# A change to a kernel

A Trainium2 kernel in raw Bass. Each change is traced through the code before it is run; then its result is given, and at the end why.

## The inputs

From the reference program:

~~~python
D_MODEL = 1024
BATCH = 1
SEQ = 512
DEPTH = 2
MIX_WIDTH = D_MODEL
ATTN_WIDTH = MIX_WIDTH // 2
POOL_WIDTH = MIX_WIDTH - ATTN_WIDTH
HEAD_DIM = 64
N_HEADS = ATTN_WIDTH // HEAD_DIM
N_KV_HEADS = 2
GROUP = N_HEADS // N_KV_HEADS
KV_WIDTH = N_KV_HEADS * HEAD_DIM
WINDOW = 128
BLOCK = 128
ROT_DIM = HEAD_DIM // 4
ROPE_THETA = 500000.0
POOL_WINDOWS = (2, 4, 8, 16)
N_POOL_GROUPS = len(POOL_WINDOWS)
POOL_GROUP_WIDTH = POOL_WIDTH // N_POOL_GROUPS
IN_WIDTH = ATTN_WIDTH + 2 * KV_WIDTH + POOL_WIDTH
D_FF = ((int(np.ceil(8 * D_MODEL / 3)) + 255) // 256) * 256
N_MOD = 6
EPS = 1e-6
NEG_INF = -1e30
DEPTH_2 = 1
HG_HEADS = 8
HG_DK = 128
HG_DV = D_MODEL // HG_HEADS
HG_DIM_K = HG_HEADS * HG_DK
HG_DIM_V = HG_HEADS * HG_DV
RET_HEADS = 4
RET_DK = 256
RET_DV = 256
RET_DIM_K = RET_HEADS * RET_DK
RET_DIM_V = RET_HEADS * RET_DV
ROPE_BASE = 10000.0
MAX_POS_OFFSET = 4096
CHUNK = 64
N_GROUPS = 4
EXPERTS_PER_GROUP = 8
N_EXPERTS = N_GROUPS * EXPERTS_PER_GROUP
def setup_inputs(seed=0):
    out = dict(first_inputs(seed))
    for name, value in second_inputs(seed + 1).items():
        if name != "x":
            out[name + "_2"] = value
    return out
def setup_inputs(seed=0):
    import zlib
    import numpy as np
    out = dict(_drawn_inputs(seed))
    spreads = {}
    factors = {'sinks': 2.987, 'b_group_2': 4.411, 'b_router_2': 2.768}
    for name, (base, spread) in spreads.items():
        noise = np.random.default_rng([zlib.crc32(name.encode()), seed]).standard_normal(out[name].shape)
        drawn = base * np.exp(spread * noise) if base else spread * noise
        out[name] = __import__('jax').numpy.asarray(drawn.astype(out[name].dtype))
    for name, factor in factors.items():
        out[name] = (out[name] * factor).astype(out[name].dtype)
    return out
~~~

## The kernel

This version passes the check below. Parts that the changes do not touch are left out, as marked.

~~~python
from contextlib import ExitStack
import concourse.bass as bass
import concourse.mybir as mybir
import numpy as np
from concourse.alu_op_type import AluOpType as ALU
F32 = mybir.dt.float32
I32 = mybir.dt.int32
F32R = mybir.dt.float32r
ACT = mybir.ActivationFunctionType
AXX = mybir.AxisListType.X
P = 128
D = 1024
KD = D // P
S = 512
T = S // P
LAYERS = 2
# ... lines 17 to 26 left out
RING = 4
# ... lines 28 to 38 left out
MOD_GROUPS = [(PRE_MIX, 0)]
# ... lines 40 to 45 left out
        for g, (_, at) in enumerate(MOD_GROUPS):
# ... lines 47 to 55 left out
RH, RDK = 4, 256
LEVELS = 7
ALPHA = 2.0 ** 0.25
RMS_EPS, LN_EPS = 1e-6, 1e-5
COL_Q, COL_F, COL_FB, COL_V, COL_G = 0, 1024, 2048, 3072, 4096
COL_RQ, COL_RK, COL_RV, COL_RG, COL_GA, COL_GB = 5120, 6144, 7168, 8192, 9216, 10240
GROUPS, PER_GROUP, EXPERTS, DE = 4, 8, 32, 512
NL = GROUPS + EXPERTS
CAP = 64
MAX_EXTRA = 16
SLOTS = 3
FIXED, WIDE = 3, 4
ORDER = [0, 1, 2, 3, 7, 8, 4, 9, 10, 5, 11, 12, 6, *range(13, EXPERTS - 1)]
BLOCKS = [(q, b) for q, p in enumerate(ORDER) for b in range(2 if FIXED <= p < FIXED + WIDE else 1)]
STATIC = len(BLOCKS)
LAST_BLOCK = {q: j for j, (q, _) in enumerate(BLOCKS)}
LOOP_SLOT = (EXPERTS - 1) % SLOTS
# ... lines 73 to 80 stand in the diff
C2 = float(np.float32(np.round((TWO_PI - C1) * 2.0**20) / 2.0**20))
C3 = float(np.float32(TWO_PI - C1 - C2))
ROUND = 1.5 * 2.0**23
def unit_freed(n):
# ... lines 85 to 92 left out
        return "mlp_lo", MLP_PIECES * l + 4 * (j + 1)
# ... lines 94 to 99 stand in the diff
    def link(self, ins):
        ins.then_inc(self.sem, 1)
        self.n += 1
        return ins
    def settle(self):
        self.eng.wait_ge(self.sem, self.n)
def shape_constants():
# ... lines 107 to 130 left out
    half = RDK // 2
    inv = 1.0 / (np.float32(10000.0) ** np.linspace(0.0, 1.0, half, dtype=np.float32))
    c["inv2"] = inv.astype(np.float32).reshape(P, 1)
    gamma = 1.0 - 2.0 ** (-5.0 - np.arange(RH, dtype=np.float64))
# ... lines 135 to 141 stand in the diff
def laid_out(inputs):
    columns = lambda a: a.reshape(LAYERS, KD, P).transpose(2, 0, 1)
    rows = lambda *parts: np.repeat(np.concatenate(parts, 1).reshape(LAYERS, 4, 512), 32, 1)
# ... lines 145 to 151 left out
def build(nc, A, K, out, stop=None):
    with ExitStack() as ctx:
        sems = {}
        def sem(name):
            if name not in sems:
                sems[name] = ctx.enter_context(nc.semaphore(name))
            return sems[name]
        arena_size = 53200
        arena_at = (nc.sbuf_base + 31) // 32 * 32
        arena = ctx.enter_context(nc.sbuf_tensor("arena", [P, arena_size], F32))
        top = [0]
        def view(memory, at, shape):
            names = "abcd"[:len(shape)]
            return memory[:, at:at + int(np.prod(shape))].rearrange(
                f"p ({' '.join(names)}) -> p {' '.join(names)}", **dict(zip(names[1:], shape[1:])))
# ... lines 167 to 172 left out
        def take(*shape):
            at = top[0]
            top[0] += int(np.prod(shape))
            assert top[0] <= arena_size, top[0]
            return view(arena, at, shape)
# ... lines 178 to 184 left out
        psum = ctx.enter_context(nc.psum_tensor("psum", [P, 8, 512], F32))
# ... lines 186 to 195 left out
        half = take(1)
        lnv, rstd = take(T), take(T)
# ... lines 198 to 257 left out
        ones = take(P)
# ... lines 259 to 296 left out
        gsig_at = top[0]
# ... lines 298 to 302 left out
        ln_g, ln_b = ln_gb[:, :, 0], ln_gb[:, :, 1]
# ... lines 304 to 307 left out
        logits = take(T, NL)
        iota = take(P)
        before = take(P)
        oh_g, gexp = take(T, GROUPS), take(T, GROUPS)
        picked = take(T, GROUPS, PER_GROUP)
# ... lines 313 to 319 stand in the diff
        steps = take(7)
        key_bias, key, place, blocks_e, wide_e, limit_e = (take(EXPERTS) for _ in range(6))
        pairs = take(EXPERTS, EXPERTS)
# ... lines 323 to 330 stand in the diff
        w2_high_at = top[0]
# ... lines 332 to 363 left out
        w13 = [[view(arena, at, (KD, DE)) for at in pair] for pair in W13_AT]
        w2s = [view(arena, at, (DE // P, D)) for at in W2_AT]
# ... lines 366 to 369 left out
        xrow = view(arena, gsig_at, (2, 512))
        ysb = view(arena, ln1_at, (2, 512))
        xsT = view(arena, ln1_at + 2 * 512, (2, KD // 2, 2 * CAP))
# ... lines 373 to 381 stand in the diff
        for n, (kind, l, j) in enumerate(UNITS):
            twice = kind == "gu" or kind == "mod" and MOD_GROUPS[l][0] == GATES
            arrivals[n % RING] += 32 if twice else 16
            loaded_at.append(arrivals[n % RING])
# ... lines 386 to 398 stand in the diff
            sp.dma_start(ccol, A["c"].rearrange("b (p k) -> p (b k)", p=P)).then_inc(sem("c_in"), 16)
            sp.dma_start(ident, K["ident"]).then_inc(sem("ident_in"), 16)
            def load(n):
                kind, l, j = UNITS[n]
                if n >= RING:
                    name, count = unit_freed(n - RING)
                    sp.wait_ge(sem(name), count)
                slot, done = ring[n % RING], ready[n % RING]
                if kind == "mod":
                    what, at = MOD_GROUPS[l]
                    w = A["ada_w"][at].rearrange("(p k) n -> p k n", p=P)[:, 2 * j:2 * j + 2]
                    dst = slot.rearrange("p (k n) -> p k n", k=2)
                    if what == GATES:
                        for a, c in enumerate((2 * D, 5 * D)):
                            sp.dma_start(dst[:, :, a * D:(a + 1) * D], w[:, :, c:c + D]).then_inc(done, 16)
# ... lines 414 to 455 left out
                hg_units(h, h % 2, ((sem("hgp_mm"), 5 * (h - 2) + 3), (sem("hgp_mm"), 5 * (h - 2) + 5)))
# ... lines 457 to 460 left out
                    waits = (sem("hgp_mm"), f + 3), (sem("hgp_mm"), f + 5)
# ... lines 462 to 485 left out
            def expert_up(e, pair, waits):
                for a, name in enumerate(("w1_2", "w3_2")):
                    sp.wait_ge(*waits[a])
                    sp.dma_start(w13[pair][a].rearrange("p (h c) n -> p h c n", h=2),
                                 A[name][0, e].rearrange("(h p c) n -> p h c n", h=2, p=P)
                                 ).then_inc(sem(f"up{pair}_loaded"), 16)
            def expert_down(e, slot, wait):
                sp.wait_ge(*wait)
                sp.dma_start(w2s[slot], A["w2_2"][0, e].rearrange("(k p) n -> p k n", p=P)
                             ).then_inc(sem(f"down{slot}_loaded"), 16)
# ... lines 496 to 500 left out
            down_first = (merged, mixed, mixed)
# ... lines 502 to 508 stand in the diff
                expert_down(e, q % SLOTS, (sem("y_mm"), freed))
# ... lines 510 to 519 stand in the diff
            if p < GU_PIECES:
# ... lines 521 to 526 left out
        def _(pool):
# ... lines 528 to 578 left out
            with nc.allow_non_contiguous_dma("small loads"):
                for dst, src in (
# ... lines 581 to 583 left out
                        (lb, A["hg_lb_logits_2"][0].rearrange("(h p) -> p h", p=P)),
                        (one_lb, A["hg_lb_logits_2"][1].rearrange("(h p) -> p h", p=P)),
# ... lines 586 to 597 stand in the diff
                    pool.wait_ge(sem("rsc_ready"), 4 * (r - 1))
                pool.dma_start(strip[:, r % 2], K["decay"][r]).then_inc(sem(f"strip{r % 2}_in"), 16)
            pool.wait_ge(sem("merge_mm"), 32)
            for dst, name in ((ln_g[:, 0], "ln1_g_2"), (ln_b[:, 0], "ln1_b_2")):
                pool.dma_start(dst, A[name][0].partition_broadcast(P)).then_inc(sem("ln0_in"), 16)
            for dst, src in ((wr[:, :, 0:GROUPS], A["w_group_2"][0].rearrange("(k p) n -> p k n", p=P)),
# ... lines 604 to 610 stand in the diff
                pool.dma_start(dst, A[name][0].partition_broadcast(P)).then_inc(sem("ln1_in"), 16)
            def ln_root(i, count):
                pool.wait_ge(sem("ln_stats"), count)
# ... lines 614 to 669 stand in the diff
# ... lines 670 to 899 left out
                features_times(what, hg_piece(b, what), slice(0, P)).then_inc(sem("hgp_mm"), 1)
# ... lines 901 to 1070 left out
            def x1_features(i):
                pe.wait_ge(sem("x1_ready"), i + 1)
# ... lines 1073 to 1075 left out
                    m = nc.tensor.transpose(psum[:, 4 + k // 4, (k % 4) * P:(k % 4 + 1) * P], x[:, i, k * P:(k + 1) * P], ident)
# ... lines 1077 to 1087 stand in the diff
                elif i == 0:
# ... lines 1089 to 1105 left out
                    x1_features(i - 1)
# ... lines 1107 to 1120 stand in the diff
                    pe.wait_ge(sem("xs_ready"), j + (1 - lag))
# ... lines 1122 to 1133 stand in the diff
                m.then_inc(sem("h_mm"), 1)
            def block_gated(j, par, lag, frees=False):
                pe.wait_ge(sem("mg_ready"), j + 1)
                if lag:
                    pe.wait_ge(sem("mgT_ready"), j + (1 - lag))
                for c in range(2):
                    m = nc.tensor.transpose(psum[:, 4 + par, c * P:(c + 1) * P], mg[:, par, c * P:(c + 1) * P], ident)
# ... lines 1141 to 1176 stand in the diff
        def _(act):
# ... lines 1178 to 1188 left out
            def pre_square(n, i):
                act.wait_ge(sem("x_ready" if n else f"x{i}_in"), T * (n - 1) + i + 1 if n else 16)
# ... lines 1191 to 1195 left out
            def to_hT(n, i):
# ... lines 1197 to 1200 left out
                for k in range(KD) if which else range(KD // 2):
# ... lines 1202 to 1204 left out
                    m = nc.scalar.activation(dst[:, i * P:(i + 1) * P], psum[:, b + k // 4, (k % 4) * P:(k % 4 + 1) * P],
                                             ACT.Identity, bias=mod_col[:, l, which, 0, k:k + 1],
                                             scale=mod_col[:, l, which, 1, k:k + 1])
# ... lines 1208 to 1322 left out
                    act.wait_ge(sem("hgp_mm"), 5 * (h - 1) + c + 1)
# ... lines 1324 to 1334 left out
                    act.wait_ge(sem("hgp_mm"), 5 * (HG - 1) + 2 * u + 2)
# ... lines 1336 to 1379 left out
                act.wait_ge(sem("hgp_mm"), 5 * h + (a + 1))
# ... lines 1381 to 1387 left out
                act.wait_ge(sem("hgp_mm"), 5 * h + 5)
# ... lines 1389 to 1530 left out
                merged_split(k)
# ... lines 1532 to 1538 stand in the diff
                    m.then_inc(sem("xT_ready"), 1) if q else C.link(m)
# ... lines 1540 to 1542 left out
            nc.scalar.activation(r4[3], r4[2], ACT.Exp).then_inc(sem("act_consts"), 1)
            def block_silu(j, par, lag):
                act.wait_ge(sem("h_mm"), j + 1)
                if lag:
                    act.wait_ge(sem("mg_ready"), j + (1 - lag))
                nc.scalar.activation(gated[:, par], psum[:, 2 + par, 0:HALF], ACT.Silu).then_inc(sem("silu_ready"), 1)
            def block_xs(j, par, lag):
                act.wait_ge(sem("xs_mm"), j + 1)
                if lag:
                    act.wait_ge(sem("h_mm"), j + (1 - lag))
                nc.scalar.activation(xsT[:, par].rearrange("p k t -> p (k t)"), bank(par), ACT.Copy
                                     ).then_inc(sem("xs_ready"), 1)
            def block_y(j, par, stored):
                act.wait_ge(sem("y_mm"), j + 1)
                if stored is not None:
                    act.wait_ge(sem(f"y{par}_stored"), stored)
                nc.scalar.activation(ysb[:, par], bank(6 + par), ACT.Copy).then_inc(sem("y_taken"), 1)
            block_xs(0, 0, 0)
            for j in range(STATIC):
# ... lines 1562 to 1578 stand in the diff
            v = nc.vector
# ... lines 1580 to 1582 left out
            v.tensor_copy(crep, csil.rearrange("p (k a) -> p k a", a=1).to_broadcast([P, KD, 32])).then_inc(sem("dve_consts"), 1)
# ... lines 1584 to 1601 left out
            def columns(g, b, at):
# ... lines 1603 to 1606 left out
                shift, scale = (mod_col[:, l, what, a].rearrange("p (j r) -> p j r", j=2) for a in range(2))
# ... lines 1608 to 2072 left out
            def norm_stats(i):
                for c in range(2):
                    C.link(v.bn_stats(bn[:, i, c], x[:, i, 512 * c:512 * c + 512]))
                C.settle()
            def layer_norm(i, n, count, done):
                v.bn_aggr(mv[:, i], bn[:, i]).then_inc(sem("ln_stats"), 1)
                dve.wait_ge(sem("ln_stats"), count)
                dve.wait_ge(sem(f"ln{n}_in"), 32)
                C.link(v.scalar_tensor_tensor(out=x[:, i], in0=x[:, i], scalar=mv[:, i, 0:1], in1=ln_g[:, n],
                                              op0=ALU.subtract, op1=ALU.mult))
                C.settle()
                dve.wait_ge(sem("ln_rstd"), count)
                v.scalar_tensor_tensor(out=x[:, i], in0=x[:, i], scalar=rstd[:, i:i + 1], in1=ln_b[:, n],
                                       op0=ALU.mult, op1=ALU.add).then_inc(done, 1)
# ... lines 2087 to 2094 left out
                layer_norm(i, 0, i + 1, sem("x1_ready"))
# ... lines 2096 to 2099 left out
            def over_tiles(a, n):
                return a.rearrange("p (a n) -> p a n", a=1).to_broadcast([P, T, n])
            def first_max(onehot, vals, vmax, n, tmp, least):
# ... lines 2103 to 2109 left out
                C.link(v.tensor_reduce(least, tmp, AXX, ALU.min))
# ... lines 2111 to 2118 stand in the diff
            gmax, least, e_diff, e_exp, e1, e2 = r4
            first_max(oh_g, lgr, gmax, GROUPS, gexp, least)
            v.tensor_tensor(gexp, lgr, last(gmax, GROUPS), ALU.subtract).then_inc(sem("dve_consts"), 1)
# ... lines 2122 to 2132 left out
            v.tensor_tensor(e_diff, e2, e1, ALU.subtract).then_inc(sem("dve_consts"), 1)
            for k in range(2):
                for i in range(T):
                    og = oh_g[:, i].rearrange("p (g a) -> p g a", a=1).to_broadcast([P, GROUPS, PER_GROUP])
# ... lines 2137 to 2143 stand in the diff
            C.link(v.tensor_scalar(e1, e_exp, 1.0, None, ALU.add))
# ... lines 2145 to 2151 left out
            C.settle()
# ... lines 2153 to 2160 stand in the diff
            C.link(v.tensor_tensor(cmp_steps, bc(cnt.rearrange("p (e a) -> p e a", a=1), EXPERTS, 7),
# ... lines 2162 to 2180 left out
# ... lines 2181 to 2186 stand in the diff
# ... lines 2187 to 2192 left out
            C.link(v.tensor_tensor(ge, ge, over_tiles(over_e, EXPERTS), ALU.mult))
# ... lines 2194 to 2208 stand in the diff
            C.link(v.tensor_scalar(table_f[:, TAB_TURNS:], ends[:, EXPERTS - 1:EXPERTS], 1.0, None, ALU.add))
# ... lines 2210 to 2218 left out
            C.link(v.tensor_reduce(at_extra, cmp_ends, AXX, ALU.add))
# ... lines 2220 to 2226 stand in the diff
                    dve.wait_ge(sem("mgT_mm"), j + (1 - lag))
                v.tensor_tensor(mg[:, par], gated[:, par], psum[:, 2 + par, HALF:2 * HALF], ALU.mult
                                ).then_inc(sem("mg_ready"), 1)
            def block_mgT(j, par, lag):
                dve.wait_ge(sem("mgT_mm"), j + 1)
                if lag:
                    dve.wait_ge(sem("y_mm"), j + (1 - lag))
                v.tensor_copy(mgT[:, par].rearrange("p c t -> p (c t)"), psum[:, 4 + par, 0:2 * P]
                              ).then_inc(sem("mgT_ready"), 1)
# ... lines 2236 to 2256 stand in the diff
    nc = _bacc.Bacc("TRN2", target_bir_lowering=False, num_devices=1)
    arrays, A, K = {}, {}, {}
    for name, a in inputs.items():
        a = np.ascontiguousarray(a)
        arrays["in_" + name] = a
        A[name] = nc.dram_tensor("in_" + name, a.shape, mybir.dt.from_np(a.dtype), kind="ExternalInput").ap()
    for name, a in {**shape_constants(), **laid_out(inputs)}.items():
        arrays["const_" + name] = a
        K[name] = nc.dram_tensor("const_" + name, a.shape, F32, kind="ExternalInput").ap()
# ... lines 2266 to 2269 left out
~~~

## The check

Each version is built for the chip and then run in the instruction-level simulator with its race detector on. The run must end, and the outputs must be finite and agree with the reference within bounds. A version can fail by a data race, a semaphore race, a deadlock, NaN or inf, wrong values, a read of memory that it has not written, or a refusal by the build. The simulator fills memory that was never written with NaN and refuses most reads of bytes that still belong to an earlier tile.

## Change 1, to the kernel above

~~~diff
--- before.py
+++ after.py
@@ -73,8 +73,7 @@
 LOOP_FREES = EXPERTS - 1 - SLOTS
 LOOP_PAR, LOOP_USES = STATIC % 2, STATIC // 2
 MAX_BLOCKS = STATIC + MAX_EXTRA
-ROW_BLOCKS = MAX_BLOCKS + 1 + (MAX_BLOCKS + 1) % 2
-Y_BLOCKS = MAX_BLOCKS + MAX_BLOCKS % 2
+ROW_BLOCKS = MAX_BLOCKS + 1
 HALF = DE // 2
 TWO_PI = 2.0 * np.pi
 C1 = 6.28125
@@ -94,6 +93,9 @@
     k0, nk = DOWN_UNITS[j]
     return "mlp_lo", MLP_PIECES * l + GU_PIECES + k0 + nk
 PIECE = 1024
+WEIGHED, SQUARED, NORMED = (1, 2, 4, 7), (3, 6, 9, 11), (5, 8, 10, 12)
+ONEHOTS, RANKS, AT, ENTRIES, X_LIST, Y_LIST, TABLE = 1, 2, 3, 4, 6, 7, 8
+MEAN, SCALED = (1, 2, 3, 5), (4, 6, 7, 8)
 class Chain:
     def __init__(self, eng, sem):
         self.eng, self.sem, self.n = eng, sem, 0
@@ -135,7 +137,8 @@
     dist = np.abs(np.arange(S + 3 * P)[None, :] - 3 * P - np.arange(P)[:, None])
     strip = gamma[:, None, None] ** dist[None] * np.where(dist == 0, 2.0, 1.0) * RDK ** -0.5
     c["iota"] = np.tile(np.arange(P, dtype=np.float32), (P, 1))
-    c["zeros"] = np.zeros((P, D), np.float32)
+    p, n = np.arange(P)[:, None], np.arange(2 * T)[None, :]
+    c["entries"] = np.concatenate([4 * S - 2 * (P * n + p), 4 * S + (p >= CAP)], 1).astype(np.float32)
     c["before"] = (np.arange(P)[:, None] < np.arange(P)[None, :]).astype(np.float32)
     c["decay"] = strip.astype(np.float32)
     return c
@@ -313,7 +316,7 @@
         es, t8 = take(T, PER_GROUP), take(T, PER_GROUP)
         oh_e = take(2, T, PER_GROUP)
         m_k = take(2, T, EXPERTS)
-        m_sum = take(T, EXPERTS)
+        m_sum = take(T + 1, EXPERTS)
         rank = take(T, EXPERTS)
         ge = take(T, EXPERTS)
         cnt, extra, ends, base_e, over_e = (take(EXPERTS) for _ in range(5))
@@ -323,8 +326,21 @@
         cmp_steps = pairs.rearrange("p a b -> p (a b)")[:, 0:EXPERTS * 7].rearrange("p (e m) -> p e m", m=7)
         cmp_ends = pairs[:, 0:MAX_EXTRA]
         r4 = [take(T) for _ in range(6)]
+        x2_sum, minus_mean, ssq2, shift2 = r4[:4]
         wts = take(2, T)
-        slot_f, slot_i = take(2, T), take(2, T)
+        slot_f, slot_at, slot_block = take(2 * T), take(2 * T), take(2 * T)
+        flat_pairs = pairs.rearrange("p a b -> p (a b)")
+        slot_k = [flat_pairs[:, T * EXPERTS * k:T * EXPERTS * (k + 1)].rearrange("p (t e) -> p t e", t=T) for k in range(2)]
+        rank_at = view(arena, gsig_at, (T, EXPERTS))
+        at_k = view(arena, gsig_at + T * EXPERTS, (2 * T, EXPERTS))
+        at_onehot = view(arena, gsig_at + 2 * 512, (2 * T, CAP))
+        block_entry = view(arena, gsig_at + 2 * 512 + 2 * T * CAP, (2 * T, ROW_BLOCKS))
+        entries = take(2 * T + 1)
+        flat_logits = logits.rearrange("p t n -> p (t n)")
+        block_starts = picked.rearrange("p t g e -> p (t g e)")[:, 0:ROW_BLOCKS]
+        entry_f, entry_over = flat_logits[:, 0:ROW_BLOCKS], flat_logits[:, ROW_BLOCKS:2 * ROW_BLOCKS]
+        x_list, y_list = before[:, 0:ROW_BLOCKS].bitcast(I32), before[:, ROW_BLOCKS:2 * ROW_BLOCKS].bitcast(I32)
+        x_now, y_now = take(1).bitcast(I32), take(1).bitcast(I32)
         TAB_LOOP, TAB_TURNS = EXPERTS - 1, EXPERTS + MAX_EXTRA
         table_f, table_i = take(TAB_TURNS + 1), take(TAB_TURNS + 1)
         align()
@@ -373,9 +389,9 @@
         gated, mg = view(arena, masks_at, (2, HALF)), view(arena, masks_at + 2 * HALF, (2, HALF))
         mgT = view(arena, rope2_at, (2, 2, P))
         yg = [[ring[k][:, i * D:(i + 1) * D] for i in range(T)] for k in range(2)]
-        x_sorted = nc.dram_tensor("x_sorted", (ROW_BLOCKS * CAP, D), F32).ap()
+        x1_rows = nc.dram_tensor("x1_rows", (2 * S, 512), F32).ap()
         x_saved = nc.dram_tensor("x_saved", (S, D), F32).ap()
-        y_dram = nc.dram_tensor("y_blocks", (Y_BLOCKS * CAP, D), F32).ap()
+        y_rows = nc.dram_tensor("y_rows", (4 * S, 512), F32).ap()
         ang2, sin_arg, cos_arg, ang2_tmp, pos2_f, pos2_i = (o_hgT[:, a] for a in range(6))
         ready = [sem(f"slot{i}_loaded") for i in range(RING)]
         arrivals, loaded_at = [0] * RING, []
@@ -386,13 +402,10 @@
         def x_done(l, which, i):
             return T * (2 * l + which) + i + 1
         def rows_of(j):
-            if not isinstance(j, int):
-                return bass.ds(j * CAP, CAP)
-            r = j
-            if j < STATIC:
-                q, b = BLOCKS[j]
-                r = ORDER[q] + min(max(ORDER[q] - FIXED, 0), WIDE) + b
-            return slice(r * CAP, (r + 1) * CAP)
+            if j >= STATIC:
+                return j
+            q, b = BLOCKS[j]
+            return ORDER[q] + min(max(ORDER[q] - FIXED, 0), WIDE) + b
         block = ctx.enter_context(nc.Block())
         @block.sync
         def _(sp):
@@ -502,7 +515,7 @@
             for e in range(FIXED):
                 expert_up(e, e, up_first[e])
                 expert_down(e, e, down_first[e])
-            sp.wait_ge(sem("table_ready"), 1)
+            sp.wait_ge(sem("routing_dve"), TABLE)
             for q in range(FIXED, EXPERTS - 1):
                 e, freed = expert_at(ORDER[q]), LAST_BLOCK[q - SLOTS] + 1
                 expert_up(e, q % SLOTS, ((sem("h_mm"), freed),) * 2)
@@ -510,10 +523,25 @@
             turns = sp.value_load(table_i[0:1, TAB_TURNS:TAB_TURNS + 1].bitcast(I32), min_val=1, max_val=MAX_EXTRA)
             with sp.Fori(0, turns) as i:
                 e = sp.value_load(table_i[0:1, bass.ds(TAB_LOOP + i, 1)].bitcast(I32), min_val=0, max_val=EXPERTS - 1)
-                expert_up(e, LOOP_SLOT, ((sem("up_free"), i + 1),) * 2)
-                expert_down(e, LOOP_SLOT, (sem("down_free"), i + 1))
+                sp.wait_ge(sem("up_free"), i + 1)
+                for h in range(2):
+                    for a, name in enumerate(("w1_2", "w3_2")):
+                        src = A[name][0, e].rearrange("(h p c) n -> p h c n", h=2, p=P)
+                        sp.dma_start(w13[LOOP_SLOT][a].rearrange("p (h c) n -> p h c n", h=2)[:, h],
+                                     src[:, h]).then_inc(sem(f"up{LOOP_SLOT}_loaded"), 16)
+                sp.wait_ge(sem("down_free"), i + 1)
+                src = A["w2_2"][0, e].rearrange("(k p) n -> p k n", p=P)
+                for h in range(2):
+                    sp.dma_start(w2s[LOOP_SLOT][:, 2 * h:2 * h + 2], src[:, 2 * h:2 * h + 2]
+                                 ).then_inc(sem(f"down{LOOP_SLOT}_loaded"), 16)
+            sp.wait_ge(sem(f"y{1 - LOOP_PAR}_stored"), 16 * ((STATIC + 1) // 2))
+            sp.wait_ge(sem(f"y{LOOP_PAR}_stored"), turns * 16 + 16 * LOOP_USES)
+            y_tokens = y_rows.rearrange("(t h) n -> t (h n)", h=2)
             for i in range(T):
-                sp.wait_ge(sem("x2_ready"), i + 1)
+                for k in range(2):
+                    sp.dma_start(yg[k][i], y_tokens[k * S + i * P:k * S + (i + 1) * P, :]).then_inc(sem(f"rows{i}_in"), 16)
+            for i in range(T):
+                sp.wait_ge(sem("x2_pool" if i < 2 else "x2_dve"), i % 2 + 1)
                 sp.dma_start(out[0, i * P:(i + 1) * P, :], x[:, i]).then_inc(sem("out_done"), 16)
             sp.wait_ge(sem("out_done"), 16 * T)
         def mlp_raw(l, p):
@@ -586,12 +614,6 @@
                         (hg_g, A["hg_norm_g_2"][0].rearrange("(h p) -> p h", p=P)),
                         (ret_g, A["ret_norm_g_2"][0].rearrange("(h p) -> p h", p=P))):
                     pool.dma_start(dst, src).then_inc(sem("const_in"), 16)
-            for n in range(ROW_BLOCKS * CAP // P):
-                if n % 5 == 0:
-                    pool.wait_ge(sem("hgp_mm"), n + 15)
-                pool.dma_start(x_sorted[n * P:(n + 1) * P, :], K["zeros"]).then_inc(sem("zeros_out"), 16)
-            for n in range(STATIC * CAP // P, Y_BLOCKS * CAP // P):
-                pool.dma_start(y_dram[n * P:(n + 1) * P, :], K["zeros"]).then_inc(sem("y_zeros_out"), 16)
             pool.wait_ge(sem("hg_out"), HG + 1)
             for r in range(RH):
                 if r >= 2:
@@ -604,7 +626,7 @@
                              (wr[:, :, GROUPS:NL], A["w_router_2"][0].rearrange("(k p) n -> p k n", p=P)),
                              (bias_r[:, 0:GROUPS], A["b_group_2"][0].partition_broadcast(P)),
                              (bias_r[:, GROUPS:NL], A["b_router_2"][0].partition_broadcast(P)),
-                             (iota, K["iota"]), (before, K["before"])):
+                             (iota, K["iota"]), (before, K["before"]), (entries, K["entries"])):
                 with nc.allow_non_contiguous_dma("small loads"):
                     pool.dma_start(dst, src).then_inc(sem("route_in"), 16)
             for dst, name in ((ln_g[:, 1], "ln2_g_2"), (ln_b[:, 1], "ln2_b_2")):
@@ -614,56 +636,87 @@
                 C.link(g.tensor_scalar(lnv[:, i:i + 1], mv[:, i, 1:2], 1.0, LN_EPS, ALU.mult, ALU.add))
                 C.settle()
                 g.tensor_tensor(rstd[:, i:i + 1], lnv[:, i:i + 1], half, ALU.pow).then_inc(sem("ln_rstd"), 1)
+            def keep_x1(i):
+                pool.wait_ge(sem("x1_ready"), i + 1)
+                pool.dma_start(x1_rows.rearrange("(t h) n -> t h n", h=2)[i * P:(i + 1) * P],
+                               x[:, i].rearrange("p (h n) -> p h n", h=2)).then_inc(sem("x1_kept"), 16)
             for i in range(T):
                 ln_root(i, i + 1)
-            pool.wait_ge(sem("slots_ready"), 1)
-            pool.wait_ge(sem("x1_ready"), T)
-            pool.wait_ge(sem("zeros_out"), 16 * (ROW_BLOCKS * CAP // P))
-            pool.wait_ge(sem("y_zeros_out"), 16 * (Y_BLOCKS * CAP // P - STATIC * CAP // P))
-            for i in range(T):
-                for k in range(2):
-                    pool.indirect_dma_start(
-                        out=x_sorted, out_offset=bass.IndirectOffsetOnAxis(ap=slot_i[:, k, i:i + 1].bitcast(I32), axis=0),
-                        in_=x[:, i], in_offset=None,
-                        bounds_check=ROW_BLOCKS * CAP - 1, oob_is_err=False).then_inc(sem("rows_out"), 16)
-            pool.wait_ge(sem("rows_out"), 2 * T * 16)
-            def block_rows(j, par):
-                for half in range(2):
-                    pool.dma_start(xrow[CAP * half:CAP * half + CAP, par], x_sorted[rows_of(j), 512 * half:512 * half + 512]
-                                   ).then_inc(sem(f"xrow{par}_in"), 16)
-            def store_block(j, par):
-                pool.wait_ge(sem("y_taken"), j + 1)
-                pool.sem_inc(sem("store_order"), 1)
-                for half in range(2):
-                    pool.dma_start(y_dram[rows_of(j), 512 * half:512 * half + 512], ysb[CAP * half:CAP * half + CAP, par]
-                                   ).then_inc(sem(f"y{par}_stored"), 16)
-            block_rows(0, 0)
-            block_rows(1, 1)
+                if i:
+                    keep_x1(i - 1)
+            keep_x1(T - 1)
+            pool.wait_ge(sem("routing_dve"), RANKS)
+            pool.wait_ge(sem("routing_dve"), ONEHOTS)
+            C.link(g.tensor_scalar(rank_at, rank, 1.0 / CAP, 0.5 / CAP - 0.5, ALU.mult, ALU.add))
+            C.settle()
+            C.link(g.tensor_scalar(rank_at, rank_at, ROUND, None, ALU.add))
+            C.settle()
+            C.link(g.tensor_scalar(rank_at, rank_at, ROUND, -float(CAP), ALU.subtract, ALU.mult))
+            C.settle()
+            C.link(g.tensor_tensor(rank_at, rank_at, rank, ALU.add))
+            C.settle()
+            for k in range(2):
+                g.tensor_tensor(at_k[:, T * k:T * k + T], m_k[:, k], rank_at, ALU.mult).then_inc(sem("routing_pool"), 1)
+            pool.wait_ge(sem("routing_dve"), AT)
+            for n in range(2 * T):
+                g.tensor_scalar(at_onehot[:, n], iota[:, 0:CAP], slot_at[:, n:n + 1], None, ALU.is_equal
+                                ).then_inc(sem("routing_pool"), 1)
+            def gather_rows(entry, par):
+                pool.indirect_dma_start(
+                    out=xrow[:, par], out_offset=None, in_=x1_rows,
+                    in_offset=bass.IndirectOffsetOnAxis(ap=entry, axis=0),
+                    bounds_check=2 * S - 1, oob_is_err=False).then_inc(sem(f"xrow{par}_in"), 16)
+            def scatter_rows(entry, par):
+                pool.indirect_dma_start(
+                    out=y_rows, out_offset=bass.IndirectOffsetOnAxis(ap=entry, axis=0),
+                    in_=ysb[:, par], in_offset=None,
+                    bounds_check=4 * S - 1, oob_is_err=False).then_inc(sem(f"y{par}_stored"), 16)
+            def at(entries, j):
+                return entries[:, rows_of(j):rows_of(j) + 1]
+            pool.wait_ge(sem("x1_kept"), 16 * T)
+            pool.wait_ge(sem("routing_dve"), X_LIST)
+            gather_rows(at(x_list, 0), 0)
+            gather_rows(at(x_list, 1), 1)
+            pool.wait_ge(sem("routing_dve"), Y_LIST)
             for j in range(STATIC):
                 if j + 2 <= STATIC:
                     pool.wait_ge(sem("xs_mm"), j + 1)
-                    block_rows(j + 2, j % 2)
-                store_block(j, j % 2)
-            pool.wait_ge(sem("table_ready"), 1)
+                    gather_rows(at(x_list, j + 2), j % 2)
+                pool.wait_ge(sem("y_taken"), j + 1)
+                scatter_rows(at(y_list, j), j % 2)
+            pool.wait_ge(sem("routing_dve"), TABLE)
             turns = pool.value_load(table_i[0:1, TAB_TURNS:TAB_TURNS + 1].bitcast(I32), min_val=1, max_val=MAX_EXTRA)
             with pool.Fori(0, turns) as i:
                 pool.wait_ge(sem("xs_mm"), i + (STATIC + 1))
                 pool.sem_inc(sem("store_order"), 1)
-                block_rows(i + (STATIC + 1), LOOP_PAR)
-                store_block(i + STATIC, LOOP_PAR)
-            pool.wait_ge(sem(f"y{LOOP_PAR}_stored"), turns * 32 + 32 * LOOP_USES)
+                g.tensor_copy(x_now, x_list[:, bass.ds(i + (STATIC + 1), 1)]).then_inc(sem("entry_ready"), 1)
+                pool.wait_ge(sem(f"y{LOOP_PAR}_stored"), i * 16 + 16 * LOOP_USES)
+                pool.sem_inc(sem("store_order"), 1)
+                g.tensor_copy(y_now, y_list[:, bass.ds(i + STATIC, 1)]).then_inc(sem("entry_ready"), 1)
+                pool.wait_ge(sem("entry_ready"), i * 2 + 2)
+                pool.sem_inc(sem("store_order"), 1)
+                gather_rows(x_now, LOOP_PAR)
+                pool.wait_ge(sem("y_taken"), i + (STATIC + 1))
+                pool.sem_inc(sem("store_order"), 1)
+                scatter_rows(y_now, LOOP_PAR)
+            pool.wait_ge(sem(f"xrow{LOOP_PAR}_in"), turns * 16 + 16 * (LOOP_USES + 1))
             pool.sem_inc(sem("store_order"), 1)
-            pool.wait_ge(sem(f"y{1 - LOOP_PAR}_stored"), 32 * ((STATIC + 1) // 2))
-            pool.wait_ge(sem(f"xrow{LOOP_PAR}_in"), turns * 32 + 32 * (LOOP_USES + 1))
-            pool.sem_inc(sem("store_order"), 1)
-            for i in range(T):
-                for k in range(2):
-                    pool.indirect_dma_start(
-                        out=yg[k][i], out_offset=None, in_=y_dram,
-                        in_offset=bass.IndirectOffsetOnAxis(ap=slot_i[:, k, i:i + 1].bitcast(I32), axis=0),
-                        bounds_check=Y_BLOCKS * CAP - 1, oob_is_err=False).then_inc(sem(f"rows{i}_in"), 16)
-            for i in range(T):
-                ln_root(i, T + i + 1)
+            def last_root(i):
+                pool.wait_ge(sem("tail_act"), SQUARED[i])
+                C.link(g.tensor_scalar(lnv[:, i:i + 1], ssq2[:, i:i + 1], 1.0 / D, LN_EPS, ALU.mult, ALU.add))
+                C.settle()
+                C.link(g.tensor_tensor(rstd[:, i:i + 1], lnv[:, i:i + 1], half, ALU.pow))
+                C.settle()
+                g.tensor_tensor(shift2[:, i:i + 1], minus_mean[:, i:i + 1], rstd[:, i:i + 1], ALU.mult).then_inc(sem("ln_rstd"), 1)
+            def last_bias(i):
+                pool.wait_ge(sem("tail_dve"), SCALED[i])
+                g.tensor_tensor(x[:, i], x[:, i], ln_b[:, 1], ALU.add).then_inc(sem("x2_pool"), 1)
+            last_root(0)
+            last_root(1)
+            last_bias(0)
+            last_root(2)
+            last_bias(1)
+            last_root(3)
         @block.tensor
         def _(pe):
             def need(kind, l, j):
@@ -1077,11 +1130,11 @@
                 m.then_inc(sem("xT_mm"), 1)
             def x1_logits(i):
                 if i == 0:
-                    pe.wait_ge(sem("route_in"), 96)
+                    pe.wait_ge(sem("route_in"), 112)
                 pe.wait_ge(sem("xT_ready"), T + i + 1)
                 for k in range(KD):
                     m = nc.tensor.matmul(psum[:, 6, i * NL:(i + 1) * NL], x1T[:, i % 2, k], wr[:, k], start=k == 0, stop=k == KD - 1)
-                m.then_inc(sem("logits_mm"), 1)
+                m.then_inc(sem("routing_mm"), 1)
             for i in range(T):
                 if i >= 2:
                     pe.wait_ge(sem("x_summed"), i - 1)
@@ -1107,14 +1160,21 @@
             x1_logits(T - 2)
             x1_features(T - 1)
             x1_logits(T - 1)
-            pe.wait_ge(sem("onehots_ready"), 1)
-            for i in range(T + 1):
-                o = psum[:, 7, i * EXPERTS:(i + 1) * EXPERTS]
-                for j in range(i):
-                    m = nc.tensor.matmul(o, ones, m_sum[:, j], start=j == 0, stop=j == T - 1)
-                if i < T:
-                    m = nc.tensor.matmul(o, before, m_sum[:, i], start=i == 0, stop=True)
-            m.then_inc(sem("ranks_mm"), 1)
+            pe.wait_ge(sem("routing_dve"), ONEHOTS)
+            nc.tensor.matmul(psum[:, 7, 0:(T + 1) * EXPERTS], before, m_sum.rearrange("p t e -> p (t e)"),
+                             start=True, stop=False)
+            for j in range(T):
+                later = m_sum[:, j].rearrange("p (a e) -> p a e", a=1).to_broadcast([P, T - j, EXPERTS])
+                m = nc.tensor.matmul(psum[:, 7, (j + 1) * EXPERTS:(T + 1) * EXPERTS].rearrange("p (t e) -> p t e", e=EXPERTS),
+                                     ones, later, start=False, stop=j == T - 1)
+            m.then_inc(sem("routing_mm"), 1)
+            for n in range(2 * T):
+                pe.wait_ge(sem("routing_dve"), ENTRIES + n // T)
+                pe.wait_ge(sem("routing_pool"), 2 + n + 1)
+                for half in range(2):
+                    m = nc.tensor.matmul(psum[CAP * half:CAP * half + CAP, 7, 0:ROW_BLOCKS], at_onehot[:, n], block_entry[:, n],
+                                         start=n == 0, stop=n == 2 * T - 1)
+            m.then_inc(sem("routing_mm"), 1)
             def block_features(j, par, rows, lag):
                 pe.wait_ge(sem(f"xrow{par}_in"), rows)
                 if lag:
@@ -1122,12 +1182,14 @@
                 for c in range(KD // 2):
                     m = nc.tensor.transpose(psum[:, par, c * P:(c + 1) * P], xrow[:, par, c:512:KD // 2], ident)
                 m.then_inc(sem("xs_mm"), 1)
-            def block_up(j, par, pair, loaded, lag):
+            def block_up(j, par, pair, loaded, lag, second=None):
                 pe.wait_ge(sem(f"up{pair}_loaded"), loaded)
                 pe.wait_ge(sem("xs_ready"), j + 1)
                 if lag:
                     pe.wait_ge(sem("mg_ready"), j + (1 - lag))
                 for k in range(KD):
+                    if k == KD // 2 and second is not None:
+                        pe.wait_ge(sem(f"up{pair}_loaded"), second)
                     for half in range(2):
                         m = nc.tensor.matmul(psum[CAP * half:CAP * half + CAP, 2 + par], xsT[:, par, k % 4, CAP * (k // 4):CAP * (k // 4) + CAP],
                                              w13_half(pair, k, half), start=k == 0, stop=k == KD - 1)
@@ -1141,36 +1203,38 @@
                     if c == 0 and frees:
                         m.then_inc(sem("up_free"), 1)
                 m.then_inc(sem("mgT_mm"), 1)
-            def block_down(j, par, slot, loaded, lag):
+            def block_down(j, par, slot, loaded, lag, second=None):
                 pe.wait_ge(sem(f"down{slot}_loaded"), loaded)
                 pe.wait_ge(sem("mgT_ready"), j + 1)
                 if lag:
                     pe.wait_ge(sem("y_taken"), j + (1 - lag))
                 for k in range(DE // P):
+                    if k == DE // P // 2 and second is not None:
+                        pe.wait_ge(sem(f"down{slot}_loaded"), second)
                     for half in range(2):
                         m = nc.tensor.matmul(psum[CAP * half:CAP * half + CAP, 6 + par],
                                              mgT[:, par, k % 2, CAP * (k // 2):CAP * (k // 2) + CAP],
                                              w2s[slot][:, k, 512 * half:512 * half + 512],
                                              start=k == 0, stop=k == DE // P - 1)
                 m.then_inc(sem("y_mm"), 1)
-            block_features(0, 0, 32, 0)
+            block_features(0, 0, 16, 0)
             for j, (q, _) in enumerate(BLOCKS):
                 par, lag, loads = j % 2, 2 if j >= 2 else 0, q // SLOTS + 1
                 block_up(j, par, q % SLOTS, 32 * loads, lag)
-                block_features(j + 1, 1 - par, 32 * ((j + 1) // 2 + 1), 2 if j >= 1 else 0)
+                block_features(j + 1, 1 - par, 16 * ((j + 1) // 2 + 1), 2 if j >= 1 else 0)
                 block_gated(j, par, lag, frees=j == LAST_BLOCK[LOOP_FREES])
                 block_down(j, par, q % SLOTS, 16 * loads, lag)
                 if j == LAST_BLOCK[LOOP_FREES]:
                     pe.wait_ge(sem("y_mm"), j + 1)
                     pe.sem_inc(sem("down_free"), 1)
-            pe.wait_ge(sem("table_ready"), 1)
+            pe.wait_ge(sem("routing_dve"), TABLE)
             turns = pe.value_load(table_i[0:1, TAB_TURNS:TAB_TURNS + 1].bitcast(I32), min_val=1, max_val=MAX_EXTRA)
             with pe.Fori(0, turns) as i:
-                j, loads = i + STATIC, (EXPERTS - 1) // SLOTS + 1
-                block_up(j, LOOP_PAR, LOOP_SLOT, i * 32 + 32 * loads, 1)
-                block_features(j + 1, LOOP_PAR, i * 32 + 32 * (LOOP_USES + 2), 1)
+                j, loads = i + STATIC, (EXPERTS - 1) // SLOTS
+                block_up(j, LOOP_PAR, LOOP_SLOT, i * 64 + (32 * loads + 32), 1, second=i * 64 + (32 * loads + 64))
+                block_features(j + 1, LOOP_PAR, i * 16 + 16 * (LOOP_USES + 2), 1)
                 block_gated(j, LOOP_PAR, 1, frees=True)
-                block_down(j, LOOP_PAR, LOOP_SLOT, i * 16 + 16 * loads, 1)
+                block_down(j, LOOP_PAR, LOOP_SLOT, i * 32 + (16 * loads + 16), 1, second=i * 32 + (16 * loads + 32))
                 pe.wait_ge(sem("y_mm"), i + (STATIC + 1))
                 pe.sem_inc(sem("down_free"), 1)
         @block.scalar
@@ -1532,7 +1596,7 @@
             for i in range(T):
                 act.wait_ge(sem("xT_mm"), T + i + 1)
                 if i >= 2:
-                    act.wait_ge(sem("logits_mm"), i - 1)
+                    act.wait_ge(sem("routing_mm"), i - 1)
                 for q in range(2):
                     m = nc.scalar.activation(x1T[:, i % 2, 4 * q:4 * q + 4],
                                              bank(4 + q).rearrange("p (k t) -> p k t", k=4), ACT.Copy)
@@ -1562,17 +1626,37 @@
                 par, lag = j % 2, 2 if j >= 2 else 0
                 block_silu(j, par, lag)
                 block_xs(j + 1, 1 - par, 2 if j >= 1 else 0)
-                block_y(j, par, 32 * (j // 2) if j >= 2 else None)
-            act.wait_ge(sem("table_ready"), 1)
+                block_y(j, par, 16 * (j // 2) if j >= 2 else None)
+            act.wait_ge(sem("routing_dve"), TABLE)
             turns = act.value_load(table_i[0:1, TAB_TURNS:TAB_TURNS + 1].bitcast(I32), min_val=1, max_val=MAX_EXTRA)
             with act.Fori(0, turns) as i:
                 j = i + STATIC
                 block_silu(j, LOOP_PAR, 1)
                 block_xs(j + 1, LOOP_PAR, 1)
-                block_y(j, LOOP_PAR, i * 32 + 32 * LOOP_USES)
-            for i in range(T):
+                block_y(j, LOOP_PAR, i * 16 + 16 * LOOP_USES)
+            def weigh(i):
                 act.wait_ge(sem(f"rows{i}_in"), 32)
-                nc.scalar.activation(yg[0][i], yg[0][i], ACT.Copy, scale=wts[:, 0, i:i + 1]).then_inc(sem("y_weighted"), 1)
+                nc.scalar.activation(yg[0][i], yg[0][i], ACT.Copy, scale=wts[:, 0, i:i + 1]).then_inc(sem("tail_act"), 1)
+            def last_square(i):
+                act.wait_ge(sem("tail_dve"), MEAN[i])
+                nc.scalar.activation(yg[1][i], x[:, i], ACT.Square, bias=minus_mean[:, i:i + 1],
+                                     accum_out=ssq2[:, i:i + 1]).then_inc(sem("tail_act"), 1)
+            def last_scale(i):
+                act.wait_ge(sem("ln_rstd"), T + i + 1)
+                nc.scalar.activation(x[:, i], x[:, i], ACT.Identity, scale=rstd[:, i:i + 1], bias=shift2[:, i:i + 1]
+                                     ).then_inc(sem("tail_act"), 1)
+            weigh(0)
+            weigh(1)
+            last_square(0)
+            weigh(2)
+            last_scale(0)
+            last_square(1)
+            weigh(3)
+            last_scale(1)
+            last_square(2)
+            last_scale(2)
+            last_square(3)
+            last_scale(3)
         @block.vector
         def _(dve):
             C = Chain(dve, sem("dve_order"))
@@ -2111,8 +2195,9 @@
                 C.settle()
                 C.link(v.tensor_tensor(onehot, tmp, last(least, n), ALU.is_equal))
                 C.settle()
-            dve.wait_ge(sem("route_in"), 96)
-            dve.wait_ge(sem("logits_mm"), T)
+            dve.wait_ge(sem("route_in"), 112)
+            C.link(v.memset(m_sum[:, T], 0.0))
+            dve.wait_ge(sem("routing_mm"), T)
             C.link(v.tensor_tensor(logits, psum[:, 6, 0:T * NL].rearrange("p (t n) -> p t n", t=T), over_tiles(bias_r, NL), ALU.add))
             C.settle()
             lgr, ler = logits[:, :, 0:GROUPS], logits[:, :, GROUPS:NL].rearrange("p t (g e) -> p t g e", g=GROUPS)
@@ -2137,7 +2222,7 @@
                     oe = oh_e[:, k, i].rearrange("p (a e) -> p a e", a=1).to_broadcast([P, GROUPS, PER_GROUP])
                     C.link(v.tensor_tensor(m_k[:, k, i].rearrange("p (g e) -> p g e", g=GROUPS), og, oe, ALU.mult))
             C.settle()
-            v.tensor_tensor(m_sum, m_k[:, 0], m_k[:, 1], ALU.add).then_inc(sem("onehots_ready"), 1)
+            v.tensor_tensor(m_sum[:, 0:T], m_k[:, 0], m_k[:, 1], ALU.add).then_inc(sem("routing_dve"), 1)
             dve.wait_ge(sem("act_consts"), 5)
             C.link(v.tensor_reduce(gmax, gexp, AXX, ALU.add))
             dve.wait_ge(sem("act_consts"), 6)
@@ -2153,8 +2238,9 @@
             C.link(v.scalar_tensor_tensor(out=key_bias, in0=key_bias, scalar=-2.0 ** 15, in1=iota[:, 0:EXPERTS],
                                           op0=ALU.mult, op1=ALU.subtract))
             C.link(v.tensor_scalar(steps, iota[:, 1:8], float(CAP), None, ALU.mult))
-            dve.wait_ge(sem("ranks_mm"), 1)
-            C.link(v.tensor_copy(rank, psum[:, 7, 0:T * EXPERTS].rearrange("p (t e) -> p t e", t=T)))
+            C.link(v.tensor_scalar(block_starts, iota[:, 0:ROW_BLOCKS], float(CAP), None, ALU.mult))
+            dve.wait_ge(sem("routing_mm"), T + 1)
+            v.tensor_copy(rank, psum[:, 7, 0:T * EXPERTS].rearrange("p (t e) -> p t e", t=T)).then_inc(sem("routing_dve"), 1)
             C.link(v.tensor_copy(cnt, psum[:, 7, T * EXPERTS:(T + 1) * EXPERTS]))
             C.settle()
             C.link(v.scalar_tensor_tensor(out=key, in0=cnt, scalar=float(EXPERTS), in1=key_bias, op0=ALU.mult, op1=ALU.add))
@@ -2181,6 +2267,7 @@
             C.link(v.tensor_scalar(extra, extra, 0.0, None, ALU.max))
             C.settle()
             C.link(v.tensor_tensor_scan(ends, ones[:, 0:EXPERTS], extra, 0.0, ALU.mult, ALU.add))
+            dve.wait_ge(sem("routing_dve"), RANKS)
             C.link(v.tensor_tensor(ge, rank, over_tiles(limit_e, EXPERTS), ALU.is_ge))
             C.settle()
             C.link(v.tensor_tensor(over_e, ends, extra, ALU.subtract))
@@ -2194,15 +2281,35 @@
             C.settle()
             C.link(v.tensor_tensor(ge, ge, over_tiles(base_e, EXPERTS), ALU.add))
             C.settle()
-            C.link(v.scalar_tensor_tensor(out=rank, in0=ge, scalar=float(CAP), in1=rank, op0=ALU.mult, op1=ALU.add))
+            C.link(v.scalar_tensor_tensor(out=ge, in0=ge, scalar=float(CAP), in1=rank, op0=ALU.mult, op1=ALU.add))
+            dve.wait_ge(sem("routing_pool"), 2)
+            v.tensor_reduce(slot_at, at_k, AXX, ALU.add).then_inc(sem("routing_dve"), 1)
             C.settle()
             for k in range(2):
-                C.link(v.tensor_tensor(m_k[:, k], m_k[:, k], rank, ALU.mult))
+                C.link(v.tensor_tensor(slot_k[k], m_k[:, k], ge, ALU.mult))
             C.settle()
             for k in range(2):
-                C.link(v.tensor_reduce(slot_f[:, k], m_k[:, k], AXX, ALU.add))
-            C.settle()
-            v.tensor_copy(slot_i.bitcast(I32), slot_f).then_inc(sem("slots_ready"), 1)
+                C.link(v.tensor_reduce(slot_f[:, T * k:T * k + T], slot_k[k], AXX, ALU.add))
+            C.settle()
+            def each(a, n):
+                return a.rearrange("p (t a) -> p t a", a=1).to_broadcast([P, T, n])
+            dve.wait_ge(sem("routing_dve"), AT)
+            C.link(v.tensor_tensor(slot_block, slot_f, slot_at, ALU.subtract))
+            C.settle()
+            for k in range(2):
+                n = slice(T * k, T * k + T)
+                C.link(v.tensor_tensor(block_entry[:, n], over_tiles(block_starts, ROW_BLOCKS), each(slot_block[:, n], ROW_BLOCKS),
+                                       ALU.is_equal))
+                C.settle()
+                v.tensor_tensor(block_entry[:, n], block_entry[:, n], each(entries[:, n], ROW_BLOCKS), ALU.mult
+                                ).then_inc(sem("routing_dve"), 1)
+            dve.wait_ge(sem("routing_mm"), T + 2)
+            C.link(v.tensor_scalar(entry_f, psum[:, 7, 0:ROW_BLOCKS], -1.0, entries[:, 2 * T:2 * T + 1], ALU.mult, ALU.add))
+            C.settle()
+            C.link(v.tensor_scalar(entry_over, entry_f, 2.0 * S, -2.0 * S, ALU.is_ge, ALU.mult))
+            C.settle()
+            v.tensor_tensor(x_list, entry_f, entry_over, ALU.add).then_inc(sem("routing_dve"), 1)
+            v.tensor_copy(y_list, entry_f).then_inc(sem("routing_dve"), 1)
             at_place, at_extra = table_f[:, 0:EXPERTS], table_f[:, EXPERTS:EXPERTS + MAX_EXTRA]
             C.link(v.tensor_tensor(pairs, bc(place.rearrange("p (a e) -> p a e", a=1), EXPERTS, EXPERTS),
                                    bc(iota[:, 0:EXPERTS].rearrange("p (b a) -> p b a", a=1), EXPERTS, EXPERTS), ALU.is_equal))
@@ -2220,7 +2327,7 @@
             C.settle()
             C.link(v.tensor_scalar(at_extra, at_extra, float(EXPERTS - 1), None, ALU.min))
             C.settle()
-            v.tensor_copy(table_i.bitcast(I32), table_f).then_inc(sem("table_ready"), 1)
+            v.tensor_copy(table_i.bitcast(I32), table_f).then_inc(sem("routing_dve"), 1)
             def block_mult(j, par, lag):
                 dve.wait_ge(sem("silu_ready"), j + 1)
                 if lag:
@@ -2236,21 +2343,37 @@
             for j in range(STATIC):
                 block_mult(j, j % 2, 2 if j >= 2 else 0)
                 block_mgT(j, j % 2, 2 if j >= 2 else 0)
-            dve.wait_ge(sem("table_ready"), 1)
+            dve.wait_ge(sem("routing_dve"), TABLE)
             turns = dve.value_load(table_i[0:1, TAB_TURNS:TAB_TURNS + 1].bitcast(I32), min_val=1, max_val=MAX_EXTRA)
             with dve.Fori(0, turns) as i:
                 block_mult(i + STATIC, LOOP_PAR, 1)
                 block_mgT(i + STATIC, LOOP_PAR, 1)
-            for i in range(T):
-                dve.wait_ge(sem("y_weighted"), i + 1)
+            def combine(i):
+                dve.wait_ge(sem("tail_act"), WEIGHED[i])
                 C.link(v.scalar_tensor_tensor(out=yg[0][i], in0=yg[1][i], scalar=wts[:, 1, i:i + 1], in1=yg[0][i],
                                               op0=ALU.mult, op1=ALU.add))
                 C.settle()
                 C.link(v.scalar_tensor_tensor(out=x[:, i], in0=x[:, i], scalar=ALPHA, in1=yg[0][i],
-                                              op0=ALU.mult, op1=ALU.add))
-                C.settle()
-                norm_stats(i)
-                layer_norm(i, 1, T + i + 1, sem("x2_ready"))
+                                              op0=ALU.mult, op1=ALU.add, accum_out=x2_sum[:, i:i + 1]))
+                C.settle()
+                v.tensor_scalar(minus_mean[:, i:i + 1], x2_sum[:, i:i + 1], -1.0 / D, None, ALU.mult).then_inc(sem("tail_dve"), 1)
+            def last_gain(i):
+                dve.wait_ge(sem("tail_act"), NORMED[i])
+                dve.wait_ge(sem("ln1_in"), 32)
+                v.tensor_tensor(x[:, i], x[:, i], ln_g[:, 1], ALU.mult).then_inc(sem("tail_dve"), 1)
+            def last_bias(i):
+                dve.wait_ge(sem("tail_dve"), SCALED[i])
+                v.tensor_tensor(x[:, i], x[:, i], ln_b[:, 1], ALU.add).then_inc(sem("x2_dve"), 1)
+            combine(0)
+            combine(1)
+            combine(2)
+            last_gain(0)
+            combine(3)
+            last_gain(1)
+            last_gain(2)
+            last_bias(2)
+            last_gain(3)
+            last_bias(3)
 def kernel(**inputs):
     import concourse.bacc as _bacc
     from concourse.bass_utils import run_bass_kernel_spmd as _run
~~~

### Trace

1. The diff, in order.
- Constants: ROW_BLOCKS is redefined, Y_BLOCKS goes, and tables of semaphore counts are added.
- Constants in DRAM: `zeros` becomes `entries`.
- SBUF: `m_sum` gets a fifth tile. Among the new names are `slot_at`, `slot_block`, `rank_at`, `at_k`, `at_onehot`, `block_entry`, `entries`, `x_list`, `y_list`, `x_now`, `y_now`.
- DRAM: `x1_rows` and `y_rows` replace the sorted arrays.
- SP: waits move to `routing_dve`. The loop's expert loads are split in halves. The final row loads move here.
- Pool: zero fills go, `keep_x1` and index work come, the loads and stores of each block's rows become indirect, and the final roots and biases change.
- PE: rank matmuls are merged, entry matmuls go into bank 7, and `second` waits are added on `up1_loaded` and `down1_loaded`.
- ACT and DVE: the last norm is split, using `tail_act`, `tail_dve`, `x2_pool` and `x2_dve`.

2. Sizes. ORDER has 31 entries and four wide positions, so STATIC = 35, LOOP_PAR = 1, LOOP_USES = 17, MAX_BLOCKS = 51. ROW_BLOCKS is 52 both before and after. `x_list` and `y_list` take columns 0:104 of the 128 in `before`. `entry_f` and `entry_over` take 104 of 144 in `logits`. The visible `take` growth is 32 + 8 + 9 + 2 = 51 floats, 204 bytes; the arena total cannot be formed because its lines are left out.

3. Rank matmuls. `before` times five tiles starts bank 7, columns 0:160. Then `ones` times `m_sum[:, j]` is added to tiles j+1..4: at j=0 four copies, at j=3 one. Tile i gets its prefix and tile 4 the count. Does tile 4 hold garbage? `v.memset(m_sum[:, T], 0.0)` is linked and settled before ONEHOTS. One start covers all 160 columns, so the has_written bits are sound.

4. Counts of `routing_dve`: `m_sum` 1, rank 2, `slot_at` 3, entries 4 and 5, `x_list` 6, `y_list` 7, table 8. These match the constants. `routing_pool`: two from `at_k`, then eight; PE waits for 3+n, from 3 to 10. `routing_mm`: logits 4, ranks 5, entries 6. All match.

5. Index arithmetic. For rank 64m+r the pool forms m + r/64 + 1/128 - 1/2, which rounds to m at both r=0 and r=63. After multiplying by -64 and adding rank, r remains. `slot_f - slot_at` is 64 times the block. The entry matmul gives 2048 - 2(512k+token), and `entry_f` is 2(512k+token)+half. Empty rows give 2048 or 2049, past the y bound of 2047. `x_list` subtracts 1024 when the value is at least 1024, so empty rows give 1024 or 1025, past 1023. The values are right.

6. Is bank 7 overwritten while DVE reads rank and cnt? PE waits for ENTRIES, after the linked cnt copy has settled. `x_list` overwrites `before` only after `routing_mm` T+2, when PE has finished with it. Block 1's down matmul into bank 7 follows gathers that wait for X_LIST, hence follows the read of bank 7.

7. Does a skipped gather row leave NaN in `xrow`? Rows past the bound keep old bytes. Columns 0:384 of parity 0 were written by `rank_at` and `at_k`; the rest is the former gsig area, whose writers are left out. Garbage that is finite stays in its own token row, and its scatter is skipped. This stays open only on unseen lines.

8. Static block loop. Gather j+2 waits for `xs_mm` j+1. Block 1 needs `xrow1_in` 16, block 2 `xrow0_in` 32, block 35 `xrow1_in` 288. Scatter counts reach 18*16 on `y0_stored` and 17*16 on `y1_stored`. In the first loop turn the pool waits for `xs_mm` 36, `y1_stored` 272 and `entry_ready` 2, then gathers column 36; PE expects 304, which is 288+16. At turn 15, column 51 is the last of 52. Overwriting `x_now` at turn 1 waits for `xs_mm` 37, after that gather landed. No cycle appears.

9. DRAM order. `x1_kept` is waited at 64, the full total, before any gather. SP waits for 288 and 272+16*turns before reading `y_rows`. Both are full totals.

10. Tail. ACT's calls give weigh 1, 2, 4, 7; square 3, 6, 9, 11; scale 5, 8, 10, 12. DVE gives combine 1, 2, 3, 5 and gain 4, 6, 7, 8. `last_bias(0)` on pool waits for gain 0, which needs ACT 5, which needs `last_root(0)`, issued earlier. `last_root(2)` then waits for ACT 9. The order closes. x*rstd - mean*rstd, with the mean of squared deviations, is the norm. SP's `i % 2 + 1` matches both x2 semaphores.

11. The loop's expert loads. SP waits for `up_free`, then issues four DMAs with no wait between them, h=0 for w1 and w3, then h=1 for w1 and w3, each `.then_inc(sem(f"up{LOOP_SLOT}_loaded"), 16)`. Slot 1 had static experts q = 1, 4, ..., 28, ten of them, so the count stands at 320. PE's first wait at turn 0 is 32*10 + 32 = 352 and its second 384. At turn 1 they are 416 and 448; at turn 15, 1312 and 1344.

12. Can 352 be met by something other than the two h=0 loads? All four may be in flight, adding up to 64. The Trainium skill's DMA page says a DMA's 16 comes from engines that finish independently, that completion is not FIFO per issuing engine, and that two in-flight DMAs sharing one semaphore can let an early threshold pass on the later one's increments. Sixteen from an h=1 load, or pieces of several, can fill the 32 while an h=0 part is missing. Then PE reads `w13_half(pair, k, half)` for k<4 with nothing ordering it after that load. `second` guards only k from 4 on. The SP queue gives no repair, since its issue order is not completion order.

13. Does any other line order the h=0 loads? PE's other waits in `block_up` are `xs_ready` and `mg_ready`, which follow the row gather and the previous block, not SP's weights. None closes it. The static waits, 32*loads, differ: the next load of a slot waits until the previous is used, so the threshold is the total of everything issued.

14. The down path has the same shape. Two DMAs of 16 are issued on `down1_loaded`; PE waits for 160+16 at turn 0, then 160+32. The second DMA's increments can meet the first wait while `w2s[1][:, 0:2]` is incomplete. At turn 15 the pair is 656 and 672.

15. Since `min_val=1`, the loop always runs, so the partial wait on `up1_loaded` is always reached. It is met by unordered increments on every schedule, even where the bytes happen to land in time. The unseen arena total and the gsig leftovers rank below it. The forecast is a semaphore race at the first loop turn's `up1_loaded` wait, with the `down1_loaded` wait next; the doubt is whether the detector orders DMAs of one queue.

Verdict before the run: it fails with a semaphore race (chance of passing: 32 in 100).

### Result

The version failed with a semaphore race.

~~~text
SemaphoreRace: PE (I-11566) waits for semaphore $122 up1_loaded >= 352, which can be met by SP (I-980) (incremented it to 336), SP (I-981) (incremented it to 352) and also by SP (I-986) (incremented it to 368), SP (I-987) (incremented it to 384): on hardware the wait may pass after either.
~~~

## Trying a fix

Steps 11 and 12 found it: at `up1_loaded` >= 352, SP's I-980 and I-981 are the `h=0` loads, I-986 and I-987 the `h=1` loads. Each half needs its own semaphore, waited at its full total; step 14's `down1_loaded` needs the same.

~~~diff
--- before.py
+++ after.py
@@ -529,10 +529,10 @@
                         src = A[name][0, e].rearrange("(h p c) n -> p h c n", h=2, p=P)
                         sp.dma_start(w13[LOOP_SLOT][a].rearrange("p (h c) n -> p h c n", h=2)[:, h],
-                                     src[:, h]).then_inc(sem(f"up{LOOP_SLOT}_loaded"), 16)
+                                     src[:, h]).then_inc(sem("up_late" if h else f"up{LOOP_SLOT}_loaded"), 16)
                 sp.wait_ge(sem("down_free"), i + 1)
                 src = A["w2_2"][0, e].rearrange("(k p) n -> p k n", p=P)
                 for h in range(2):
                     sp.dma_start(w2s[LOOP_SLOT][:, 2 * h:2 * h + 2], src[:, 2 * h:2 * h + 2]
-                                 ).then_inc(sem(f"down{LOOP_SLOT}_loaded"), 16)
+                                 ).then_inc(sem("down_late" if h else f"down{LOOP_SLOT}_loaded"), 16)
             sp.wait_ge(sem(f"y{1 - LOOP_PAR}_stored"), 16 * ((STATIC + 1) // 2))
             sp.wait_ge(sem(f"y{LOOP_PAR}_stored"), turns * 16 + 16 * LOOP_USES)
@@ -1190,5 +1190,5 @@
                 for k in range(KD):
                     if k == KD // 2 and second is not None:
-                        pe.wait_ge(sem(f"up{pair}_loaded"), second)
+                        pe.wait_ge(sem("up_late"), second)
                     for half in range(2):
                         m = nc.tensor.matmul(psum[CAP * half:CAP * half + CAP, 2 + par], xsT[:, par, k % 4, CAP * (k // 4):CAP * (k // 4) + CAP],
@@ -1211,5 +1211,5 @@
                 for k in range(DE // P):
                     if k == DE // P // 2 and second is not None:
-                        pe.wait_ge(sem(f"down{slot}_loaded"), second)
+                        pe.wait_ge(sem("down_late"), second)
                     for half in range(2):
                         m = nc.tensor.matmul(psum[CAP * half:CAP * half + CAP, 6 + par],
@@ -1232,8 +1232,8 @@
             with pe.Fori(0, turns) as i:
                 j, loads = i + STATIC, (EXPERTS - 1) // SLOTS
-                block_up(j, LOOP_PAR, LOOP_SLOT, i * 64 + (32 * loads + 32), 1, second=i * 64 + (32 * loads + 64))
+                block_up(j, LOOP_PAR, LOOP_SLOT, i * 32 + (32 * loads + 32), 1, second=i * 32 + 32)
                 block_features(j + 1, LOOP_PAR, i * 16 + 16 * (LOOP_USES + 2), 1)
                 block_gated(j, LOOP_PAR, 1, frees=True)
-                block_down(j, LOOP_PAR, LOOP_SLOT, i * 32 + (16 * loads + 16), 1, second=i * 32 + (16 * loads + 32))
+                block_down(j, LOOP_PAR, LOOP_SLOT, i * 16 + (16 * loads + 16), 1, second=i * 16 + 16)
                 pe.wait_ge(sem("y_mm"), i + (STATIC + 1))
                 pe.sem_inc(sem("down_free"), 1)
~~~

Turn 0 waits for 352 on `up1_loaded`, 32 on `up_late`, 176 on `down1_loaded` and 16 on `down_late`, each the total issued. The next turn's loads follow `up_free` and `down_free`, which PE raises after these waits. Two more semaphores are taken, likely within the limit since the change dropped several. A fault hidden behind this one, such as stale `xrow` bytes or an order in the tail, is the larger risk. Chance of passing: 74 in 100.

The patched version passed the check.

The run confirms that the named race is gone and no other is found in the simulator; it was not run on a chip. The patch cures the fault: every weight wait in the loop now equals the total issued on its semaphore, and the split loads with their two-stage waits stay. The `"down_late"` part answers a race that no run reported and was not tested alone. That the two semaphores fit rested on left-out lines; the build accepted them. A semaphore for each half is one cure and not the only one: a first wait for all that has been issued, 384 at turn 0, would also end this race, but PE could then not start on the first half alone.

## Why change 1 failed

The deciding rule is on the Trainium skill's DMA page: completion is not FIFO per issuing engine, and a later DMA's engine increments can fill an earlier one's count on a shared semaphore. That page reports stale reads for this pattern, so a chip is exposed to harm. Before the change the loop's waits were safe because each counted every load issued on its semaphore, and `up_free` or `down_free` held back the next turn.

The trace in hindsight. The forecast was right. Step 12 decided it, on the counts of step 11. Step 15's doubt about DMAs of one queue is settled: the detector does not order the increments of these loads by the order in which SP issued them. The down race of step 14 was not reported; the patched version removes it with `"down_late"`. Step 7 rested on left-out writers of the gsig area and step 2 left the arena total open; the patched version keeps those lines and passed in the simulator.

To carry over. For each wait for at least a count, find the increments on its semaphore that the count leaves out, and check that each is ordered after the wait or after the increments that the wait counts. Where one is ordered after neither, as with the second half of a split load in flight on the same semaphore, reaching the count does not say which load landed.
